# A change to a kernel

A Trainium2 kernel in Tile. Each change is traced through the code before it is run; then its result is given, and at the end why.

## The inputs

From the reference program:

~~~python
D_MODEL = 1024
BATCH = 1
SEQ = 1024
DEPTH = 1
HEAD_DIM = 64
N_ATTN_HEADS = 8
N_GMLP_GROUPS = 8
D_ATTN = N_ATTN_HEADS * HEAD_DIM
D_GMLP = N_GMLP_GROUPS * HEAD_DIM
D_MIX = D_ATTN + D_GMLP
D_IN = 3 * D_ATTN + 2 * D_GMLP
DILATIONS = ((128, 1), (512, 4), (2048, 16))
ROPE_THETA = 500000.0
ROPE_DIM = HEAD_DIM // 4
CHUNK = 128
D_FF = 2816
CONV_WIDTH = 3
D_PLE = 256
LN_EPS = 1e-5
ALPHA = (2.0 * DEPTH) ** 0.25
BETA = (8.0 * DEPTH) ** -0.25
NEG_INF = -1e30
kernel_name = "hybrid_dilated_attn_gmlp_deepnorm_layer"
_first_inputs = setup_inputs
_narrow_inputs = setup_inputs
~~~

The reference program's inputs, by name, type and shape:

~~~text
x: float32 [1, 1024, 1024]
p: float32 [1, 1, 1024, 256]
positions: int32 [1, 1024]
w_in: float32 [1, 1024, 2560]
ln_z_g: float32 [1, 512]
ln_z_b: float32 [1, 512]
w_s: float32 [1, 8, 128, 128]
b_s: float32 [1, 8, 128]
w_o: float32 [1, 1024, 1024]
ln1_g: float32 [1, 1024]
ln1_b: float32 [1, 1024]
w_ff_a: float32 [1, 1024, 2816]
w_ff_b: float32 [1, 1024, 2816]
conv_w: float32 [1, 3, 2816]
conv_b: float32 [1, 2816]
w_ff_down: float32 [1, 2816, 1024]
ln2_g: float32 [1, 1024]
ln2_b: float32 [1, 1024]
w_ple_gate: float32 [1, 1024, 1024]
b_ple_gate: float32 [1, 1024]
w_ple_in: float32 [1, 256, 1024]
ln3_g: float32 [1, 1024]
ln3_b: float32 [1, 1024]
~~~

## The kernel

This version passes the check below. Parts that the changes do not touch are left out, as marked.

~~~python
import collections
import math
from contextlib import ExitStack
import concourse.bass as bass
import concourse.tile as tile
from concourse import mybir
from concourse._compat import with_exitstack
import concourse._compat as _compat
def _warn_once_fixed(msg, *args, **kwargs):
    kwargs.pop("level", None)
    pass
_compat.warn_once_per_call_stack = _warn_once_fixed
_compat.log.warn_once_per_call_stack = _warn_once_fixed
try:
    import concourse.bass as _b
    _b.log.warn_once_per_call_stack = _warn_once_fixed
except Exception:
    pass
F32 = mybir.dt.float32
F32R = mybir.dt.float32r
I32 = mybir.dt.int32
AF = mybir.ActivationFunctionType
OP = mybir.AluOpType
PSUM = bass.MemoryType.PSUM
DRAM = bass.MemoryType.DRAM
S = 1024
DM = 1024
NT = S // 128
KB = DM // 128
H = 8
DH = 64
DFF = 2816
NF = DFF // 128
NG = NF // 2
DPLE = 256
ALPHA = 2.0 ** 0.25
EPS = 1e-5
NEG = -1e30
INV_FREQ = [1.0, 0.1939227432012558, 0.03760603070259094, 0.007292664609849453,
            0.0014142135623842478, 0.00027424818836152554, 5.3182957344688475e-05,
            1.0313385246263351e-05]
MAGIC = 12582912.0
TWO_PI = (6.28125, 0.0019350051879882812, 3.0199159819567e-07)
PI_CLAMP = 3.1415925
@with_exitstack
def hybrid_layer(ctx, tc, x, xT, pT, pos, w_in, ln_z_g, ln_z_b, w_sT, b_sT, w_o,
# ... lines 47 to 49 left out
    PE, ACT, DVE, POOL, SP = nc.tensor, nc.scalar, nc.vector, nc.gpsimd, nc.sync
    ctx.enter_context(tc.manual_schedule())
    consts = ctx.enter_context(tc.tile_pool(name="consts", bufs=1))
    pool = ctx.enter_context(tc.tile_pool(name="pool", bufs=1))
    small = ctx.enter_context(tc.tile_pool(name="small", bufs=2))
    dram = ctx.enter_context(tc.tile_pool(name="dram", bufs=1, space=DRAM))
    def big(shape, dt, name):
        return pool.tile(shape, dt, name=name, tag="L", bufs=3)
    def page(shape, dt, name):
        return pool.tile(shape, dt, name=name, tag="pg", bufs=24)
    def wpage(shape, dt, name):
        return pool.tile(shape, dt, name=name, tag="w", bufs=12)
    def rawpage(shape):
        return pool.tile(shape, F32, name="raw", tag="raw", bufs=2)
    psR = ctx.enter_context(tc.tile_pool(name="psR", bufs=1, space=PSUM, side="right"))
    psL, n_t, n_d = [], [0], [0]
    def psum_left(name):
        close_psum()
        cm = tc.tile_pool(name=name, bufs=2, space=PSUM)
        psL.extend([cm.__enter__(), cm])
    def close_psum():
        if psL:
            psL[1].__exit__(None, None, None)
            psL.clear()
    def ps1(tag):
        if tag == "T":
            tag = ("D1", "B", "B")[n_t[0] % 3]
            n_t[0] += 1
        if tag == "P":
            return psL[0].tile([128, 512], F32, name=tag, tag=tag, bufs=4)
        if tag in ("S", "O"):
            return psL[0].tile([128, 512], F32, name=tag, tag=tag, bufs=2)
        return psR.tile([128, 512], F32, name=tag, tag=tag, bufs=2 if tag == "B" else 1)
    def psA(name):
        return psL[0].tile([128, 1024], F32, name=name, tag="A", bufs=2)
    def psB(name):
        return ps1("B")
    def psD(name):
        n_d[0] += 1
        return ps1(f"D{(n_d[0] + 1) % 2}")
    def copy(eng, dst, src):
        if eng is ACT:
            ACT.activation(dst, src, AF.Copy)
        else:
            eng.tensor_copy(dst, src)
    def split(hi, lo, src, hi_eng=ACT, lo_eng=DVE):
        copy(hi_eng, hi, src)
        lo_eng.tensor_tensor(lo, src, hi.bitcast(F32), OP.subtract)
    def load_w(src, shape, name, hi_eng=ACT, lo_eng=POOL, parts=1, alloc=wpage):
        raw = rawpage(shape)
        hi = alloc(shape, F32R, name + "h")
        lo = alloc(shape, F32R, name + "l")
        n = shape[1] // parts
        for q in range(parts):
            SP.dma_start(raw[:, q * n:(q + 1) * n], src[:, q * n:(q + 1) * n])
        for q in range(parts):
            sl = slice(q * n, (q + 1) * n)
            split(hi[:, sl], lo[:, sl], raw[:, sl], hi_eng, lo_eng)
        return hi, lo
    def mm3(ps, sh, sl, mh, ml, first, last):
        PE.matmul(ps, sh, mh, start=first, stop=False)
        PE.matmul(ps, sh, ml, start=False, stop=False)
        PE.matmul(ps, sl, mh, start=False, stop=last)
    def bcast(dst, vec, n, eng=SP):
        eng.dma_start(dst, bass.AP(tensor=vec.tensor, offset=vec.offset, ap=[[0, 128], [1, n]]))
        return dst
    ctx.callback(close_psum)
    psum_left("psA1")
    ident = consts.tile([128, 128], F32, name="ident")
    mask = consts.tile([128, S], F32, name="mask")
    posi = consts.tile([128, NT], I32, name="posi")
    inv = consts.tile([128, 8], F32, name="inv")
    bs = consts.tile([128, H], F32, name="bs")
    cw = consts.tile([128, NF, 4], F32, name="cw")
    warm = wpage([128, 512], mybir.dt.bfloat16, "warm")
    DVE.memset(warm, 0.0)
    neghalf = consts.tile([128, 1], F32, name="neghalf")
    POOL.memset(neghalf, -0.5)
    negone = consts.tile([128, 2], F32, name="negone")
    POOL.memset(negone, -1.0)
    cos_t = consts.tile([128, NT, 8], F32, name="cos_t")
    sin_t = consts.tile([128, NT, 8], F32, name="sin_t")
    def ln_stats(src, n, eps=EPS):
        nch = n // 512
        st = small.tile([128, 2, 6], F32, name="st", bufs=2)
        for c in range(nch):
            DVE.bn_stats(st[:, c, :], src[:, c * 512:(c + 1) * 512])
        return ln_rs(st[:, 0:nch, :], eps)
    def ln_rs(st, eps):
        mv = small.tile([128, 2], F32, name="mv", bufs=3)
        DVE.bn_aggr(mv, st)
        rs = small.tile([128, 1], F32, name="rs", bufs=3)
        POOL.tensor_scalar(rs, mv[:, 1:2], eps, None, op0=OP.add)
        POOL.tensor_tensor(rs, rs, neghalf, OP.pow)
        return mv, rs
    def ln_dve(dst, src, mv, rs, g_bc, b_bc):
        DVE.scalar_tensor_tensor(dst, src, mv[:, 0:1], g_bc, op0=OP.subtract, op1=OP.mult)
        DVE.scalar_tensor_tensor(dst, dst, rs[:, 0:1], b_bc, op0=OP.mult, op1=OP.add)
    def ln_act_pool(dst, src, mv, rs, g_bc, b_bc):
        nb = small.tile([128, 1], F32, name="nb", bufs=2)
        DVE.scalar_tensor_tensor(nb, mv[:, 0:1], -1.0, rs, op0=OP.mult, op1=OP.mult)
        ACT.activation(dst, src, AF.Identity, bias=nb[:, 0:1], scale=rs[:, 0:1])
        POOL.tensor_tensor(dst, dst, g_bc, OP.mult)
        POOL.tensor_tensor(dst, dst, b_bc, OP.add)
    x1acc_d = dram.tile([NT, 128, DM], F32, name="x1acc_d")
    x1_d = dram.tile([NT, 128, DM], F32, name="x1_d")
    hid_d = dram.tile([NG, 128, 7, 512], F32, name="hid_d")
    xr, xh, xl, wr = {}, {}, {}, {}
    def load_x(kh, th, k):
        kk, c = divmod(k, 2)
        if c == 0:
            xr[kh, th, kk] = page([128, 2, 512], F32, "xr")
        SP.dma_start(xr[kh, th, kk][:, c, :], xT[kh, th, :, k, :])
    def load_win(g, kh, k):
        kk, c = divmod(k, 2)
        if c == 0:
            wr[g, kh, kk] = wpage([128, 2, 512], F32, "wr")
        SP.dma_start(wr[g, kh, kk][:, c, :], w_in[g, 2 * kh + kk, :, c, :])
    def blk4(d, a, b, k):
        return d[a, b, k // 2][:, k % 2, :]
    def split_x(kh, tp):
        h = xh[kh, tp] = page([128, 4, 256], F32R, "xh")
        l = xl[kh, tp] = page([128, 4, 256], F32R, "xl")
        for kk in range(2):
            src = xr[kh, tp // 2, kk][:, :, (tp % 2) * 256:(tp % 2 + 1) * 256]
            split(h[:, 2 * kk:2 * kk + 2], l[:, 2 * kk:2 * kk + 2], src, ACT, POOL)
    def xs(a, k, i):
        return a[k // 4, i // 2][:, k % 4, (i % 2) * 128:(i % 2 + 1) * 128]
    class Loader:
        def __init__(self, srcs, shape, name, lo_eng=POOL):
            self.srcs, self.shape, self.name, self.lo_eng = srcs, shape, name, lo_eng
            self.done = []
        def load(self, n=1):
            for _ in range(n):
                self.done.append(load_w(self.srcs[len(self.done)], self.shape, self.name, lo_eng=self.lo_eng))
        def __getitem__(self, k):
            return self.done[k]
    def group(g, lo_eng=DVE):
        return Loader([w_in[g, s] for s in range(4)], [128, 2, 512], "wi", lo_eng)
    for k in range(4):
        load_win(3, 0, k)
        load_x(0, 0, k)
    for k in range(4):
        load_win(3, 1, k)
        load_x(1, 0, k)
    for k in range(4):
        load_x(0, 1, k)
        load_x(1, 1, k)
        load_win(4, 0, k)
    for k in range(4):
        load_win(4, 1, k)
    gbz = page([128, 2, 512], F32, "gbz")
    bcast(gbz[:, 0, :], ln_z_g, 512)
    bcast(gbz[:, 1, :], ln_z_b, 512)
    SP.dma_start(ident, c_id)
    SP.dma_start(bs, b_sT)
    SP.dma_start(posi, pos)
    bcast(inv, c_inv, 8)
    SP.dma_start(cw, conv)
    SP.dma_start(mask, c_mask)
    wsr = rawpage([128, H, 128])
    SP.dma_start(wsr, w_sT)
    u = big([128, NT, 512], F32, "u")
    znh = big([128, NT, 512], F32R, "znh")
    znl = big([128, NT, 512], F32R, "znl")
    zb = [page([128, 2, 512], F32, "z") for _ in range(4)]
    ch, s3 = [], []
    aop, bop = {}, {}
    def in_quads(k):
        return ([blk4(xr, kh, th, k) for th, kh in ((0, 0), (0, 1), (1, 0), (1, 1))]
                + [blk4(wr, g, kh, k) for kh, g in ((0, 3), (0, 4), (1, 3), (1, 4))])
    def in_add(n):
        if n >= 28:
            return
        p, k = divmod(n, 4)
        a11, a12, a21, a22, b11, b12, b21, b22 = in_quads(k)
        if p == 2 and k % 2 == 0:
            ch.append(page([128, 2, 512], F32, "ch"))
        if p == 4 and k % 2 == 0:
            s3.append(rawpage([128, 2, 512]))
        c = ch[k // 2][:, k % 2, :] if p >= 2 else None
        if p == 2:
            POOL.tensor_tensor(c, a21, a22, OP.add)
            DVE.tensor_tensor(b11, b12, b11, OP.subtract)
        elif p == 3:
            POOL.tensor_tensor(c, c, a11, OP.subtract)
            DVE.tensor_tensor(b11, b22, b11, OP.subtract)
        elif p == 4:
            POOL.tensor_tensor(s3[k // 2][:, k % 2, :], a11, a21, OP.subtract)
            DVE.tensor_tensor(b12, b22, b12, OP.subtract)
        elif p == 5:
            POOL.tensor_tensor(b21, b21, b11, OP.subtract)
        elif p == 6:
            POOL.tensor_tensor(c, a12, c, OP.subtract)
    def in_prep(n):
        if n >= 28:
            return
        p, k = divmod(n, 4)
        a11, a12, a21, a22, b11, b12, b21, b22 = in_quads(k)
        c = ch[k // 2][:, k % 2, :] if p >= 2 else None
        d = s3[k // 2][:, k % 2, :] if p == 4 else None
        A = aop[n] = page([128, 2, 512], F32R, "aop")
        B = bop[n] = (wpage if n % 5 < 2 else page)([128, 2, 512], F32R, "bop")
        split(A[:, 0], A[:, 1], (a11, a12, c, c, d, a22, c)[p])
        split(B[:, 0], B[:, 1], (b11, b21, b11, b11, b12, b21, b22)[p], ACT, DVE if p < 2 else POOL)
    banks = {}
    def in_evac(p, t):
        b = banks[p][t]
        z0, z1, u0, u1 = zb[t // 2][:, t % 2, :], zb[2 + t // 2][:, t % 2, :], u[:, t, :], u[:, 4 + t, :]
        if p == 0:
            copy(ACT, z0, b)
        for q, dst, src in ((1, u0, z0), (2, z1, z0), (3, u1, z0), (3, z0, z1), (4, z1, z0), (4, u1, u1),
                            (5, u1, u1), (6, z0, z0)):
            if p == q:
                DVE.tensor_tensor(dst, src, b, OP.add)
        for q, dst in ((1, u0), (4, z1), (5, u1), (6, z0)):
            if p == q:
                ACT.activation(dst, dst, AF.Gelu)
        if p in (4, 6):
            z_new.append(t if p == 6 else 4 + t)
    z_new, z_prev = [], []
    def z_step():
        if z_prev:
            i, zz, stats = z_prev.pop()
            ln_dve(zz, zz, *stats, gbz[:, 0, :], gbz[:, 1, :])
            split(znh[:, i, :], znl[:, i, :], zz)
        if z_new:
            i = z_new.pop(0)
            zz = zb[i // 2][:, i % 2, :]
            z_prev.append((i, zz, ln_stats(zz, 512)))
    wt = psA("zA")
    for _ in range(10):
        PE.matmul(wt[:, 0:512], warm[:, 0:128], warm, start=True, stop=True)
    for n in range(4):
        in_prep(n)
    WOL = Loader([w_o[4 + k] for k in range(4)], [128, 1024], "wol", POOL)
    for n in range(28):
        p, k = divmod(n, 4)
        if k == 0:
            if p % 2 == 0:
                pa = [psA("zA"), psA("zA")]
                banks[p] = [pa[t // 2][:, (t % 2) * 512:(t % 2 + 1) * 512] for t in range(4)]
            else:
                banks[p] = [psB("zB"), psB("zB"), psD("zD"), psD("zD")]
        A, B = aop.pop(n), bop.pop(n)
        for t in range(4):
            ts = slice(t * 128, (t + 1) * 128)
            mm3(banks[p][t], A[:, 0, ts], A[:, 1, ts], B[:, 0], B[:, 1], k == 0, k == 3)
        if p:
            in_evac(p - 1, k)
        in_add(n + 5)
        in_prep(n + 4)
        if n == 8:
            POOL.affine_select(wsr, wsr, pattern=[[0, H], [1, 128]], compare_op=OP.is_ge, fill=0.0,
                               base=0, channel_multiplier=-1)
            wsh = wpage([128, H, 128], F32R, "wsh")
            wsl = wpage([128, H, 128], F32R, "wsl")
            split(wsh, wsl, wsr)
        if n > 20:
            z_step()
    for t in range(4):
        in_evac(6, t)
    z_step()
    def dense_pair(j, W, pa):
        for k in range(KB):
            mh = W[k // 2][0][:, k % 2, :]
            ml = W[k // 2][1][:, k % 2, :]
            for t in range(2):
                i = 2 * j + t
                mm3(pa[:, t * 512:(t + 1) * 512], xs(xh, k, i), xs(xl, k, i), mh, ml, k == 0, k == KB - 1)
            yield
    def run(gen):
        for _ in gen:
            pass
    def gmlp(ch):
        for g in range(H):
            ps = (psB if g % 2 else psD)("gps")[:, 0:256]
            psv = ps.rearrange("p (c d) -> p c d", c=4)
            cs, gs = slice(4 * ch, 4 * ch + 4), slice(g * 64, (g + 1) * 64)
            mm3(psv, wsh[:, g, :], wsl[:, g, :], znh[:, cs, gs], znl[:, cs, gs], True, True)
            uv = u[:, cs, gs]
            DVE.scalar_tensor_tensor(uv, psv, bs[:, g:g + 1], uv, op0=OP.add, op1=OP.mult)
            yield
    gms = {}
    def gm_T(i):
        gt = psB("gt")
        for k in range(4):
            PE.transpose(gt[:, k * 128:(k + 1) * 128], u[:, i, k * 128:(k + 1) * 128], ident)
        gm = page([128, 2, 512], F32R, "gm")
        split(gm[:, 0, :], gm[:, 1, :], gt)
        gms[i] = gm
    def wo_mm(ps, a, hf, WO):
        cs = slice(hf * 512, (hf + 1) * 512)
        for k in range(4):
            mm3(ps, a(0, k), a(1, k), WO[k][0][:, cs], WO[k][1][:, cs], k == 0, k == 3)
    Wv = group(2)
    Wv.load(1)
    xrs = {}
    def wo_low(i):
        gm = gms.pop(i)
        xr = page([128, DM], F32, "xres")
        ACT.dma_start(xr, x[i * 128:(i + 1) * 128, :])
        for hf in range(2):
            ps = psD("wops")
            wo_mm(ps, lambda hl, k: gm[:, hl, k * 128:(k + 1) * 128], hf, WOL)
            xsl = xr[:, hf * 512:(hf + 1) * 512]
            DVE.scalar_tensor_tensor(xsl, xsl, ALPHA, ps, op0=OP.mult, op1=OP.add)
        for q in list(xrs):
            ACT.dma_start(x1acc_d[q], xrs.pop(q))
        xrs[i] = xr
    run(gmlp(1))
    WOL.load(4)
    gm_T(4)
    gm_T(5)
    wo_order = [4, 5, 6, 7, 0, 1, 2, 3]
    for n, i in enumerate(wo_order):
        if n == 3:
            run(gmlp(0))
            gm_T(0)
            gm_T(1)
        wo_low(i)
        if n < 2 or 3 < n < 6:
            gm_T(wo_order[n + 2])
        if n < 2:
            z_step()
            z_step()
        if n == 4:
            Wv.load(1)
        split_x(n % 2, n // 2)
    Wv.load(2)
    for q in list(xrs):
        ACT.dma_start(x1acc_d[q], xrs.pop(q))
    rp = page([128, 3, NT, 8], F32, "rp")
    posf, ang, nn = rp[:, 0, 0, :], rp[:, 1], rp[:, 2]
    DVE.tensor_copy(posf, posi)
    DVE.tensor_tensor(ang, posf[:, :, None].to_broadcast([128, NT, 8]),
                      inv[:, None, :].to_broadcast([128, NT, 8]), OP.mult)
    for sc in (1024.0, 1.0):
        DVE.tensor_scalar(nn, ang, 1.0 / (2.0 * math.pi * sc), MAGIC, op0=OP.mult, op1=OP.add)
        DVE.tensor_scalar(nn, nn, -MAGIC, None, op0=OP.add)
        for cc in TWO_PI:
            DVE.scalar_tensor_tensor(ang, nn, -cc * sc, ang, op0=OP.mult, op1=OP.add)
    DVE.tensor_scalar(ang, ang, PI_CLAMP, -PI_CLAMP, op0=OP.min, op1=OP.max)
    ACT.activation(sin_t, ang, AF.Sin)
    DVE.tensor_scalar(nn, ang, -1.0, None, op0=OP.mult)
    DVE.tensor_tensor(nn, nn, ang, OP.max)
    DVE.tensor_scalar(nn, nn, -1.0, math.pi / 2, op0=OP.mult, op1=OP.add)
    ACT.activation(cos_t, nn, AF.Sin)
    KE = big([128, 4, S], F32R, "KE")
    KO = big([128, 4, S], F32R, "KO")
    VL = big([128, 4, H, 128], F32R, "VL")
    VP = {}
    def vs(kb):
        if kb < 4:
            return VL[:, kb]
        if kb not in VP:
            VP[kb] = page([128, H, 128], F32R, "VP")
        return VP[kb]
    W = Wv
    Wk = group(1)
    for j in range(4):
        pa = psA("vps")
        run(dense_pair(j, W, pa))
        if j == 1:
            Wk.load(2)
        if j == 3:
            Wk.load(2)
        for t in range(2):
            v = vs(2 * j + t)
            split(v[:, :, 0:64], v[:, :, 64:128], pa[:, t * 512:(t + 1) * 512].rearrange("p (h d) -> p h d", h=H))
    def rope(tok, j):
        tv = tok.rearrange("p a (h d) -> p a h d", h=H)
        cb = cos_t[:, 2 * j:2 * j + 2, None, :].to_broadcast([128, 2, H, 8])
        sb = sin_t[:, 2 * j:2 * j + 2, None, :].to_broadcast([128, 2, H, 8])
        r = page([128, 4, 2, H, 8], F32, "rt")
        x1 = tv[:, :, :, 0:8]
        x2 = tv[:, :, :, 8:16]
        POOL.tensor_tensor(r[:, 0], x1, cb, OP.mult)
        POOL.tensor_tensor(r[:, 1], x2, sb, OP.mult)
        POOL.tensor_tensor(r[:, 2], x2, cb, OP.mult)
        POOL.tensor_tensor(r[:, 3], x1, sb, OP.mult)
        POOL.tensor_tensor(x1, r[:, 0], r[:, 1], OP.subtract)
        POOL.tensor_tensor(x2, r[:, 2], r[:, 3], OP.add)
    def tok_T(tok, t, tag="B"):
        kt = ps1(tag)
        for k in range(4):
            PE.transpose(kt[:, k * 128:(k + 1) * 128], tok[:, t, k * 128:(k + 1) * 128], ident)
        return kt.rearrange("p (a b) -> p a b", a=4)
    def k_post(j, tok, t):
        kt = tok_T(tok, t)
        ts = slice((2 * j + t) * 128, (2 * j + t + 1) * 128)
        copy(ACT, KE[0:64, :, ts], kt[0:64])
        copy(ACT, KO[64:128, :, ts], kt[64:128])
        DVE.tensor_tensor(KE[64:128, :, ts], kt[0:64], KE[0:64, :, ts].bitcast(F32), OP.subtract)
        DVE.tensor_tensor(KO[0:64, :, ts], kt[64:128], KO[64:128, :, ts].bitcast(F32), OP.subtract)
    QE, QO, QL = {}, {}, {}
    def q_post(j, t):
        tok = q_toks[j]
        if t == 0:
            QE[j] = page([128, 4, 256], F32R, "qe")
            QO[j] = page([128, 4, 256], F32R, "qo")
            QL[j] = page([128, 4, 256], F32R, "ql")
        qe, qo, ql = QE[j], QO[j], QL[j]
        kt = tok_T(tok, t, "T")
        ts = slice(t * 128, (t + 1) * 128)
        copy(ACT, qe[0:64, :, ts], kt[0:64])
        copy(ACT, qo[64:128, :, ts], kt[64:128])
        copy(ACT, qo[0:64, :, ts], kt[64:128])
        def rest():
            copy(DVE, qe[64:128, :, ts], kt[0:64])
            DVE.tensor_tensor(ql[0:64, :, ts], kt[0:64], qe[0:64, :, ts].bitcast(F32), OP.subtract)
            DVE.tensor_tensor(ql[64:128, :, ts], kt[64:128], qo[64:128, :, ts].bitcast(F32), OP.subtract)
        return rest
    W = Wk
    Wq = group(0)
    post = None
    for j in range(4):
        pa = psA("kps")
        g = dense_pair(j, W, pa)
        if post is not None:
            for t in range(2):
                for _ in range(5 - 3 * t):
                    next(g)
                k_post(*post, t)
        run(g)
        if j == 1:
            Wq.load(2)
        if j == 3:
            Wq.load(2)
        tok = page([128, 2, 512], F32, "tok")
        ACT.activation(tok.rearrange("p a b -> p (a b)"), pa, AF.Copy)
        rope(tok, j)
        post = (j, tok)
    W = Wq
    q_toks = {}
    def q_dense(j):
        tok = page([128, 2, 512], F32, "tok")
        for t in range(2):
            ps = ps1("O") if j == 1 and t == 1 else ps1("D0")
            i = 2 * j + t
            for k in range(KB):
                mm3(ps, xs(xh, k, i), xs(xl, k, i), W[k // 2][0][:, k % 2, :], W[k // 2][1][:, k % 2, :],
                    k == 0, k == KB - 1)
                if k % 2 == 1 and k < KB - 1:
                    yield
            ACT.activation(tok[:, t, :], ps, AF.Copy, scale=0.125)
            yield
        rope(tok, j)
        q_toks[j] = tok
    pa = psA("qps")
    g = dense_pair(0, W, pa)
    for t in range(2):
        for _ in range(5 - 3 * t):
            next(g)
        k_post(*post, t)
    run(g)
    q_toks[0] = page([128, 2, 512], F32, "tok")
    ACT.activation(q_toks[0].rearrange("p a b -> p (a b)"), pa, AF.Copy, scale=0.125)
    rope(q_toks[0], 0)
    psum_left("psSO")
    WOU = []
    def load_wou():
        for k in range(4):
            raw = rawpage([128, DM])
            hi = wpage([128, DM], F32R, "wouh")
            lo = wpage([128, DM], F32R, "woul")
            WOU.append((hi, lo))
            SP.dma_start(raw, w_o[k])
            if k:
                yield
            for hf in range(2):
                cs = slice(hf * 512, (hf + 1) * 512)
                copy(ACT, hi[:, cs], raw[:, cs])
                yield
                POOL.tensor_tensor(lo[:, cs], raw[:, cs], hi[:, cs].bitcast(F32), OP.subtract)
            if k == 0:
                yield
    unit_state = {}
    mixes = {}
    def unit_PV(I, h, m, pt):
        st = unit_state[I, h]
        if m == 0:
            st["o"] = ps1("O")
        o = st["o"]
        for kb in (2 * m, 2 * m + 1):
            full = kb <= 2 * I
            src = (kb - 2 * m) * 256
            osl = o[:, 0:256] if full else o[:, 128:256]
            wd = 256 if full else 128
            v = vs(kb)[:, h, :]
            for hl in range(2):
                PE.matmul(osl, v, pt[:, hl, src:src + wd], start=kb == 0 and hl == 0,
                          stop=kb == 2 * I + 1 and hl == 1)
    def unit_out(I, h):
        st = unit_state.pop((I, h))
        o = st["o"]
        p, odd = divmod(h, 2)
        if h == 0:
            mixes[I] = wpage([128, 4, 256], F32, "mixf")
        r, r2 = (slice(64, 128), slice(0, 64)) if odd else (slice(0, 64), slice(64, 128))
        ot = small.tile([128, 256], F32, name="ot", bufs=1)
        copy(ACT, ot[r], o[r2, 0:256])
        mix = mixes[I][r, p, :]
        later.append(lambda: DVE.tensor_tensor(mix, o[r, 0:256], ot[r], OP.add))
    x1 = {}
    lnp = []
    def ln1_gen(i, quick):
        xr = x1[i]
        st = small.tile([128, 2, 6], F32, name="st", bufs=2)
        for c in range(2):
            DVE.bn_stats(st[:, c, :], xr[:, c * 512:(c + 1) * 512])
            if not quick:
                yield
        mv = small.tile([128, 2], F32, name="mv", bufs=3)
        DVE.bn_aggr(mv, st)
        rs = small.tile([128, 1], F32, name="rs", bufs=3)
        POOL.tensor_scalar(rs, mv[:, 1:2], EPS, None, op0=OP.add)
        POOL.tensor_tensor(rs, rs, neghalf, OP.pow)
        if quick:
            ln_dve(xr, xr, mv, rs, *lnp)
            SP.dma_start(x1_d[i], xr)
            return
        yield
        nb = small.tile([128, 1], F32, name="nb", bufs=2)
# ... lines 574 to 587 left out
    def advance():
        for g in list(sides):
            if next(g, "end") == "end":
                sides.remove(g)
    mix_hl = {}
    def mix_pages():
        return wpage([128, 4, 256], F32R, "mixh"), wpage([128, 4, 256], F32R, "mixl")
    def early_mix(I):
        mh, ml = mix_hl[I] = mix_pages()
        mf = mixes[I]
        copy(ACT, mh[:, 0:3], mf[:, 0:3])
        later.append(lambda: DVE.tensor_tensor(ml[:, 0:3], mf[:, 0:3], mh[:, 0:3].bitcast(F32), OP.subtract))
    def wo_up(I):
        if not lnp:
            lnp.append(bcast(page([128, DM], F32, "g1"), ln1_g, DM))
            lnp.append(bcast(page([128, DM], F32, "b1"), ln1_b, DM))
        mf = mixes.pop(I)
        mh, ml = mix_hl.pop(I, None) or mix_pages()
        for t in range(2):
            xr = x1[2 * I + t] = page([128, DM], F32, "x1")
            SP.dma_start(xr, x1acc_d[2 * I + t])
        for ps in ((slice(3, 4),) if I == 3 else (slice(0, 2), slice(2, 4))):
            copy(ACT, mh[:, ps], mf[:, ps])
            yield "stop"
            DVE.tensor_tensor(ml[:, ps], mf[:, ps], mh[:, ps].bitcast(F32), OP.subtract)
# ... lines 613 to 627 left out
    def s_chunks(I):
        out = []
        for part in range(2):
            n = (2 * I + part + 1) * 128
            out += [(part, c0, min(512, n - c0), c0 + 512 >= n) for c0 in range(0, n, 512)]
        return out
    def unit_S(I, h, chunk):
# ... lines 635 to 640 left out
        K = KO if odd else KE
        r = slice(64, 128) if odd else slice(0, 64)
        q_lo = QL[I][r, p, ts]
        if part == 0 and c0 == 0:
            st["den"] = small.tile([128, 2], F32, name="den", bufs=5)
            st["nmx"] = small.tile([128, 4], F32, name="nmx", bufs=5)
# ... lines 647 to 668 left out
        def ttr():
            DVE.tensor_tensor_reduce(dst, o, mask[:, m0:m0 + w_], op0=OP.add, op1=OP.min,
                                     accum_out=acc, scale=-1.0, scalar=prev)
        return ttr
    def unit_exp(I, h, part):
        st = unit_state[I, h]
        ACT.activation(st[part], st[part], AF.Exp, bias=st["m", part], scale=-1.0,
                       accum_out=st["den"][:, part:part + 1])
    def unit_norm(I, h):
        st = unit_state[I, h]
        rd = small.tile([128, 2], F32, name="rd", bufs=4)
        POOL.tensor_tensor(rd, st["den"], negone, OP.pow)
        for part in range(2):
            POOL.tensor_scalar(st[part], st[part], rd[:, part:part + 1], 1.0, op0=OP.mult, op1=OP.mult)
    def unit_T(I, h, m):
        st = unit_state[I, h]
        pp = ps1("T")
        blocks = [(0, 2 * m), (1, 2 * m)] + ([(0, 2 * m + 1)] if m < I else []) + [(1, 2 * m + 1)]
        for n, (part, kb) in enumerate(blocks):
            PE.transpose(pp[:, n * 128:(n + 1) * 128], st[part][:, kb * 128:(kb + 1) * 128], ident)
        w_ = len(blocks) * 128
        pt = page([128, 2, 512], F32R, "pt")
        copy(ACT, pt[:, 0, 0:w_], pp[:, 0:w_])
        later.append(lambda: DVE.tensor_tensor(pt[:, 1, 0:w_], pp[:, 0:w_], pt[:, 0, 0:w_].bitcast(F32),
                                               OP.subtract))
        return pt
# ... lines 695 to 699 left out
    def pump(k):
        for _ in range(k):
            while queue:
                r = next(queue[0], "end")
                if r != "end":
                    break
                queue.pop(0)
            if queue and r == "stop":
                return
    def attention(plan):
# ... lines 710 to 713 left out
        def flush(keep):
            while len(pending) > keep:
                a = pending.pop(0)
                unit_PV(*a)
                if a[2] == a[0]:
                    outs.append(a[:2])
        for n in range(-3, len(units)):
            if n in plan:
                plan[n]()
            news = []
            v = s_ptr
            if v < len(units) and v - n <= 3 and sum(pages_of[max(n, 0):v + 1]) <= 6:
                news = [(v, ch) for ch in s_chunks(units[v][0])]
                s_ptr += 1
            banks = units[n][0] + 1 if n >= 0 else 1
            for m in range(banks):
                take = -(-len(news) // (banks - m))
                ttrs = [unit_S(*units[v], ch) for v, ch in news[:take]]
                for f in ttrs + later:
# ... lines 733 to 737 left out
                for v, ch in news[:take]:
                    if ch[3]:
                        due.append((slot + 1, "e", lambda v=v, p=ch[0]: unit_exp(*units[v], p)))
                        if ch[0] == 1:
                            due.append((slot + 2, "n", lambda v=v: unit_norm(*units[v])))
                news = news[take:]
                if n >= 0:
# ... lines 745 to 748 left out
                if posts and slot >= posts[0][0] and posts[0][1] in q_toks:
                    later.append(q_post(*posts.pop(0)[1:]))
                pump(rate[0])
                for o in outs:
# ... lines 753 to 766 left out
    class XOp:
        def __init__(self, alloc):
            self.hl = alloc()
        def dst(self, hl, j):
            cs = slice(j * 128, (j + 1) * 128)
            if len(self.hl) == 1:
                return [(self.hl[0][:, hl, :, cs], slice(0, 4))]
            return [(self.hl[2 * hl + c][:, :, cs], slice(2 * c, 2 * c + 2)) for c in range(2)]
        def mov(self, hl, k):
            if len(self.hl) == 1:
                return self.hl[0][:, hl, k, :]
            return self.hl[2 * hl + k // 2][:, k % 2, :]
    def op_big():
        return [big([128, 2, 4, 512], F32R, "xop")]
    def op_pages(alloc):
        return lambda: [alloc([128, 2, 512], F32R, "xop") for _ in range(4)]
    op_alloc = {"B11": op_big, "B21": op_big, "T2": op_big, "B22": op_pages(wpage),
                "T3": op_pages(page), "T1": op_pages(page), "T4": op_pages(page)}
    xops, tc12, tc34 = {}, {}, {}
    def t_pair(eng, j):
        e, o = x1[2 * j], x1[2 * j + 1]
        t = tc12[j] = page([128, DM], F32, "tc12")
        eng.tensor_tensor(t[:, 0:512], o[:, 0:512], e[:, 0:512], OP.subtract)
        eng.tensor_tensor(t[:, 512:1024], o[:, 512:1024], t[:, 0:512], OP.subtract)
    def t_pair2(eng, j):
        o = x1[2 * j + 1]
        t = tc34[j] = page([128, DM], F32, "tc34")
        eng.tensor_tensor(t[:, 0:512], o[:, 512:1024], o[:, 0:512], OP.subtract)
    def t_pair3(eng, j):
        e, t = x1[2 * j], tc34[j]
        eng.tensor_tensor(t[:, 512:1024], e[:, 512:1024], tc12[j][:, 512:1024], OP.subtract)
    def op_src(op, j):
        if op == "B11":
            return x1[2 * j][:, 0:512]
        if op == "B21":
            return x1[2 * j][:, 512:1024]
        if op == "B22":
            return x1[2 * j + 1][:, 512:1024]
        t = tc12 if op in ("T1", "T2") else tc34
        return t[j][:, 0:512] if op in ("T1", "T3") else t[j][:, 512:1024]
    def op_T(op, j, tag="B", defer=False):
# ... lines 808 to 814 left out
        his, los = xops[op].dst(0, j), xops[op].dst(1, j)
        for hi, sl in his:
            copy(ACT, hi, pv[:, sl])
        def sub():
            for (hi, sl), (lo, _) in zip(his, los):
                DVE.tensor_tensor(lo, pv[:, sl], hi.bitcast(F32), OP.subtract)
        if defer:
            later.append(sub)
        else:
            sub()
    def xt_gen():
        for j in range(2):
            for op in ("B11", "B21"):
                op_T(op, j, tag="S", defer=True)
                yield "stop"
# ... lines 830 to 845 left out
    def at_12():
        pump(20)
        sides.append(wou)
    def at_17():
        while next(wou, "end") != "end":
            pass
        rate[0] = 2
        queue.append(wo_up(0))
    def at_20():
        queue.append(wo_up(1))
    def at_25():
        rate[0] = 1
        queue.append(wo_up(2))
    attention({12: at_12, 17: at_17, 20: at_20, 25: at_25,
               30: lambda: queue.append(xt_gen()), 31: lambda: early_mix(3)})
    pump(100)
    raws = {}
    def load_raw(w, g, e):
        src = w_a if w == 0 else w_b
        r = rawpage([128, DM]) if e == 0 else wpage([128, DM], F32, "wraw")
        SP.dma_start(r, src[2 * g + e])
        raws[w, e] = r
    SEQ = ("A11", "A12", "S2", "S3", "A22", "S1", "S4")
    XOPS = ("B11", "B21", "T2", "T3", "T4", "T1", "B22")
    wops, s24 = {}, {}
    LO, HI = slice(0, 512), slice(512, 1024)
    def prep_s(w, eng):
        r0, r1 = raws[w, 0], raws[w, 1]
        t = s24[w] = page([128, DM], F32, "s24")
        eng.tensor_tensor(r0[:, LO], r0[:, LO], r1[:, LO], OP.subtract)
        eng.tensor_tensor(t[:, LO], r1[:, HI], r0[:, LO], OP.subtract)
    def prep(q, alloc=None, eng=POOL):
# ... lines 878 to 881 left out
        op = SEQ[p]
        alloc = alloc or wpage
        r0, r1 = raws[w, 0], raws.get((w, 1))
        if op == "S2":
# ... lines 886 to 892 left out
        t = alloc([128, 2, 4, 128], F32R, "wop")
        split(t[:, 0].rearrange("p a b -> p (a b)"), t[:, 1].rearrange("p a b -> p (a b)"), src[0][:, src[1]],
              ACT, eng)
        wops[q] = t
# ... lines 897 to 901 left out
    def eo(t, e):
        return t.rearrange("p (j e c) -> p e j c", e=2, c=128)[:, e]
    def blk(t):
        return t.rearrange("p (j c) -> p j c", c=128)
    def product(q, cs=slice(0, 512)):
        g, r = divmod(q, 14)
        p, w = divmod(r, 2)
        tag = ("P", "P") if p % 2 == 0 else (("D0", "D1") if g == 0 or p == 3 else ("B", "B"))
        if cs.start == 0:
            banks[p, w] = ps1(tag[w])
        bank = banks[p, w]
        t, x = wops[q], xops[XOPS[p]]
        if cs.stop == 512:
            del wops[q]
        for k in range(4):
            mm3(bank[:, cs], t[:, 0, k, :], t[:, 1, k, :], x.mov(0, k)[:, cs], x.mov(1, k)[:, cs], k == 0, k == 3)
    def evac(q):
# ... lines 919 to 926 left out
        c0, c1 = ctile[g, w, 0], ctile.get((g, w, 1))
        bank = blk(banks.pop((p, w)))
        if p == 0:
            copy(ACT, eo(c0, 0), bank)
        if p == 2:
            DVE.tensor_tensor(eo(c0, 1), eo(c0, 0), bank, OP.add)
            DVE.tensor_tensor(eo(c0, 0), eo(c0, 0), blk(banks.pop((1, w))), OP.add)
        if p == 3:
            DVE.tensor_tensor(eo(c1, 1), eo(c0, 1), bank, OP.add)
# ... lines 936 to 942 left out
    def conv1(g, e):
        f = 2 * g + e
        c = ctile.pop((g, 0, e))
        t = tt[g, e] = page([128, S], F32, "ht")
        ACT.activation(t, c, AF.Identity, bias=cw[:, f, 3:4], scale=cw[:, f, 2:3])
        DVE.scalar_tensor_tensor(t[:, 1:S], c[:, 0:S - 1], cw[:, f, 1:2], t[:, 1:S], op0=OP.mult, op1=OP.add)
        DVE.scalar_tensor_tensor(t[:, 2:S], c[:, 0:S - 2], cw[:, f, 0:1], t[:, 2:S], op0=OP.mult, op1=OP.add)
    def conv2(g, e):
        ACT.activation(tt[g, e], tt[g, e], AF.Gelu)
    def conv3(g, e):
        POOL.tensor_tensor(tt[g, e], tt[g, e], ctile[g, 1, e], OP.mult)
    def hid_out(g):
        t0, t1 = tt.pop((g, 0)), tt.pop((g, 1))
        c0, c1 = ctile.pop((g, 1, 0)), ctile.pop((g, 1, 1))
        DVE.tensor_tensor(blk(c0[:, LO]), eo(t0, 0), eo(t0, 1), OP.subtract)
        DVE.tensor_tensor(blk(c0[:, HI]), eo(t1, 1), blk(c0[:, LO]), OP.subtract)
# ... lines 959 to 966 left out
    HIDX = {"A11": 0, "A12": 1, "A22": 2, "S3": 3, "S2": 4, "S4": 5, "S1": 6}
# ... lines 968 to 1000 left out
    DSEQ = ("A11", "A12", "S2", "S4", "S3", "S1", "A22")
    wd0, wd1 = [], []
    aops, bops, araw = {}, {}, {}
    def load_wd0(q):
        wd0.append(big([128, 4, DM], F32, "wd0"))
        for g in range(4 * q, min(4 * q + 4, NG)):
            SP.dma_start(wd0[q][:, g % 4, :], w_down[2 * g])
    def load_wd1(n):
        for g in range(len(wd1), min(len(wd1) + n, NG)):
            wd1.append(page([128, DM], F32, "wd1"))
            SP.dma_start(wd1[g], w_down[2 * g + 1])
    def load_x1(n):
        for i in order[len(x1r):len(x1r) + n]:
            x1r.append(i)
            x1[i] = page([128, DM], F32, "x1r")
            SP.dma_start(x1[i], x1_d[i])
# ... lines 1017 to 1019 left out
    def fetch():
        if not starts:
            return
        p, g = starts.pop(0)
        m = min(2, NG - g)
        r = rawpage([128, 2, 512])
        SP.dma_start(r[:, 0:m, :], hid_d[g:g + m].rearrange("g p o n -> p g o n")[:, :, HIDX[DSEQ[p]], :])
        for c in range(m):
            araw[p * NG + g + c] = r
    def prep_down(n):
        if n >= 7 * NG:
            return
        p, g = divmod(n, NG)
        ra = araw.pop(n)[:, g % 2, :]
        A = aops[n] = wpage([128, 2, 512], F32R, "aop")
        split(A[:, 0], A[:, 1], ra, ACT, POOL)
        if g % 2 or g == NG - 1:
            fetch()
# ... lines 1038 to 1041 left out
        if p == 2:
            DVE.tensor_tensor(b11, b12, b11, OP.subtract)
            src = wpage([128, 512], F32, "t2")
            DVE.tensor_tensor(src, b22, b11, OP.subtract)
            DVE.tensor_tensor(b21, b21, src, OP.subtract)
# ... lines 1047 to 1051 left out
        B = bops[n] = wpage([128, 2, 512], F32R, "bop")
        split(B[:, 0], B[:, 1], src)
    swap = {2: lambda: load_wd0(0), 3: lambda: (fetch(), fetch()), 4: lambda: load_wd0(1),
            6: lambda: load_wd0(2), 9: lambda: load_wd1(2), 11: lambda: prep_down(0), 12: lambda: load_wd1(2),
            13: lambda: prep_down(1)}
    first = {1: "T2 3", 2: "B22 0", 3: "T3 0 T3 1", 4: "T3 2 T3 3", 5: "T4 0 T4 1", 6: "T4 2 T4 3",
             7: "T1 0 T1 1", 8: "T1 2 T1 3", 9: "B22 1 B22 2", 10: "B22 3"}
    todo = collections.defaultdict(list)
    LOOK = 5
    for q in range(NG * 14):
# ... lines 1062 to 1069 left out
        if 0 < q < 5:
            t_pair3(POOL, q - 1)
        a = first.get(q, "").split()
        for op, j in zip(a[::2], a[1::2]):
            op_T(op, int(j))
        for f, *a in todo.pop(q, ()):
            f(*a)
        if q + LOOK >= 4:
# ... lines 1078 to 1085 left out
    DEST = [[(0, 0), (0, 1), (1, 1), (1, 0)], [(0, 0)], [(0, 1), (1, 1), (1, 0)], [(0, 1)], [(1, 1), (1, 0)],
# ... lines 1087 to 1089 left out
    def evac_down(e, hf, j, bank):
        d = x1[2 * j + e][:, HI if hf else LO]
        if (e, hf, j) in touched:
            DVE.tensor_tensor(d, d, bank, OP.add)
        else:
            touched.add((e, hf, j))
            DVE.scalar_tensor_tensor(d, d, ALPHA, bank, op0=OP.mult, op1=OP.add)
    def drain(k):
        for _ in range(min(k, len(evq))):
            evac_down(*evq.pop(0))
    def down_product(p, hook=None):
        tags = ("B", "B", "D0", "D1") if p in (1, 3, 5) else ("P",) * 4
        bank = [ps1(t) for t in tags]
        for g in range(NG):
            n = p * NG + g
            A, B = aops.pop(n), bops.pop(n)
# ... lines 1106 to 1108 left out
            if n == 0:
                evac(14 * NG - 1)
            for f, *a in todo.pop(14 * NG + n, ()):
                f(*a)
            prep_down(n + 2)
# ... lines 1114 to 1126 left out
    def load_gate(k):
        graw[k] = page([128, DM], F32, "graw")
        SP.dma_start(graw[k], w_gate[k])
    def split_gate(k):
        if wgh[k // 4] is None:
            wgh[k // 4] = big([128, 4, DM], F32R, "wgh")
        if k == 0:
            wgl0.append(big([128, 4, DM], F32R, "wgl0"))
        hi = wgh[k // 4][:, k % 4, :]
        lo = wgl0[0][:, k, :] if k < 4 else wpage([128, DM], F32R, "wgl")
        split(hi, lo, graw.pop(k), ACT, DVE if k % 2 else POOL)
        wg[k] = (hi, lo)
    plraw, pl = [], []
    def load_ple(k):
        plraw.append(page([128, DM], F32, "plraw"))
        SP.dma_start(plraw[-1], w_ple[k] if k < 2 else pT[k - 2])
    def split_ple():
        hi, lo = page([128, DM], F32R, "plh"), page([128, DM], F32R, "pll")
        split(hi, lo, plraw.pop(0), ACT, POOL)
        pl.append((hi, lo))
    g2 = bcast(page([128, DM], F32, "g2"), ln2_g, DM, SP)
    b2 = bcast(page([128, DM], F32, "b2"), ln2_b, DM, SP)
    x2T = {}
    def x2_T(i, split_banks=False):
# ... lines 1151 to 1159 left out
        if split_banks:
            for c in range(2):
                split(x2h[:, 4 * c:4 * c + 4, :], x2l[:, 4 * c:4 * c + 4, :],
                      pts[c].rearrange("p (a b) -> p a b", a=4))
        else:
            split(x2h, x2l, pt.rearrange("p (a b) -> p a b", a=KB))
        x2T[i] = (x2h, x2l)
    def gate(i, nxt, mid):
        x2h, x2l = x2T.pop(i)
        ts = slice(i * 128, (i + 1) * 128)
        last = nxt is None
        th = page([128, DM], F32, "th")
        pieces = [slice(0, 512), slice(512, 768), slice(768, 1024)] if last else [slice(0, 512), slice(512, 1024)]
        st = small.tile([128, 3, 6], F32, name="st3", bufs=1)
        for n, cs in enumerate(pieces):
# ... lines 1175 to 1191 left out
            DVE.bn_stats(st[:, n, :], t)
        mv, rs = ln_rs(st[:, 0:len(pieces), :], 4.0 * EPS)
        if not last:
            ln_act_pool(th, th, mv, rs, g3, b3)
# ... lines 1196 to 1206 left out
    def ln2(i):
        mv, rs = ln_stats(x1[i], DM)
        return lambda: ln_dve(x1[i], x1[i], mv, rs, g2, b2)
    rests = []
    def hook5(g):
        for k, a, b in ((4, 1, 3), (5, 2, 4), (6, 3, 5), (7, 4, 6), (0, 6, 8), (1, 7, 9), (2, 8, 10), (3, 9, 11)):
            if g == a:
                load_gate(k)
            if g == b:
                split_gate(k)
    def hook6(g):
# ... lines 1218 to 1227 left out
        if g in (2, 4, 6):
            rests.pop()()
        if g == 8:
            x2_T(0, True)
# ... lines 1232 to 1236 left out
    psum_left("psA3")
    g3 = bcast(rawpage([128, DM]), ln3_g, DM)
    b3 = bcast(rawpage([128, DM]), ln3_b, DM)
    for n, i in enumerate(order):
        nxt = order[n + 1] if n + 1 < NT else None
        gate(i, nxt, ln2(order[n + 3]) if n + 3 < NT else None)
def kernel(**inputs):
# ... lines 1244 to 1257 left out
    lay["b_sT"] = a["b_s"][0].T
    lay["w_o"] = a["w_o"][0].reshape(8, 128, DM)
    lay["ln1_g"] = a["ln1_g"][0]
    lay["ln1_b"] = a["ln1_b"][0]
# ... lines 1262 to 1284 left out
    for name, v in lay.items():
        v = np.ascontiguousarray(v)
        arrays[f"in_{name}_dram"] = v
        args[name] = nc.dram_tensor(f"in_{name}_dram", v.shape, mybir.dt.from_np(v.dtype),
                                    kind="ExternalInput").ap()
    args["out"] = nc.dram_tensor("out_0_dram", (S, DM), F32, kind="ExternalOutput").ap()
# ... lines 1291 to 1295 left out
~~~

## The check

Each version is built for the chip and then run in the instruction-level simulator with its race detector on. The run must end, and the outputs must be finite and agree with the reference within bounds. A version can fail by a data race, a semaphore race, a deadlock, NaN or inf, wrong values, a read of memory that it has not written, or a refusal by the build. The simulator fills memory that was never written with NaN and refuses most reads of bytes that still belong to an earlier tile. Tile gives a tile its slot at its first write; tiles of one tag take their slots in the order in which the code first writes them, while other ready work may be reordered; a deadlock over slots is found when the kernel is built.

## Change 1, to the kernel above

~~~diff
--- before.py
+++ after.py
@@ -267,22 +267,32 @@
                 ACT.activation(dst, dst, AF.Gelu)
         if p in (4, 6):
             z_new.append(t if p == 6 else 4 + t)
-    z_new, z_prev = [], []
+    z_new, z_mid, z_lo = [], [], []
     def z_step():
-        if z_prev:
-            i, zz, stats = z_prev.pop()
+        if z_lo:
+            z_lo.pop(0)()
+        if z_mid:
+            i, zz, stats = z_mid.pop(0)
             ln_dve(zz, zz, *stats, gbz[:, 0, :], gbz[:, 1, :])
-            split(znh[:, i, :], znl[:, i, :], zz)
+            copy(ACT, znh[:, i, :], zz)
+            z_lo.append(lambda: DVE.tensor_tensor(znl[:, i, :], zz, znh[:, i, :].bitcast(F32), OP.subtract))
         if z_new:
             i = z_new.pop(0)
             zz = zb[i // 2][:, i % 2, :]
-            z_prev.append((i, zz, ln_stats(zz, 512)))
+            z_mid.append((i, zz, ln_stats(zz, 512)))
     wt = psA("zA")
     for _ in range(10):
         PE.matmul(wt[:, 0:512], warm[:, 0:128], warm, start=True, stop=True)
     for n in range(4):
         in_prep(n)
-    WOL = Loader([w_o[4 + k] for k in range(4)], [128, 1024], "wol", POOL)
+    WOL, wol_raw = [], []
+    def load_wol():
+        wol_raw.append(rawpage([128, DM]))
+        SP.dma_start(wol_raw[-1], w_o[4 + len(WOL) + len(wol_raw) - 1])
+    def split_wol():
+        hi, lo = wpage([128, DM], F32R, "wolh"), wpage([128, DM], F32R, "woll")
+        split(hi, lo, wol_raw.pop(0), ACT, POOL)
+        WOL.append((hi, lo))
     for n in range(28):
         p, k = divmod(n, 4)
         if k == 0:
@@ -307,9 +317,10 @@
             split(wsh, wsl, wsr)
         if n > 20:
             z_step()
-    for t in range(4):
-        in_evac(6, t)
-    z_step()
+        if n in (20, 21, 24, 26):
+            load_wol()
+        if n in (23, 25, 26, 27):
+            split_wol()
     def dense_pair(j, W, pa):
         for k in range(KB):
             mh = W[k // 2][0][:, k % 2, :]
@@ -357,9 +368,12 @@
         for q in list(xrs):
             ACT.dma_start(x1acc_d[q], xrs.pop(q))
         xrs[i] = xr
+    z_step()
+    z_step()
     run(gmlp(1))
-    WOL.load(4)
     gm_T(4)
+    for t in range(4):
+        in_evac(6, t)
     gm_T(5)
     wo_order = [4, 5, 6, 7, 0, 1, 2, 3]
     for n, i in enumerate(wo_order):
@@ -370,7 +384,7 @@
         wo_low(i)
         if n < 2 or 3 < n < 6:
             gm_T(wo_order[n + 2])
-        if n < 2:
+        if n < 3:
             z_step()
             z_step()
         if n == 4:
~~~

### Trace

1. The hunks, in order.
 - `z_step`: `z_prev` becomes `z_mid` and `z_lo`. The `znl` subtraction is put in a lambda that the next call runs. Touches `znh`, `znl` (tag "L", [128, 8, 512]), `zb`, `gbz`.
 - `WOL` becomes a list, filled by `load_wol` (tag "raw", bufs 2) and `split_wol` (tag "w", bufs 12).
 - In the loop of 28, `load_wol` runs at n = 20, 21, 24, 26 and `split_wol` at n = 23, 25, 26, 27. The four `in_evac(6, t)` and one `z_step` after the loop are removed.
 - Before `run(gmlp(1))` come two `z_step()`. `WOL.load(4)` goes. The `in_evac(6, t)` calls move behind `gm_T(4)`.
 - In the `wo_order` loop, `z_step` pairs run for n < 3 instead of n < 2.

2. The WOL index, `4 + len(WOL) + len(wol_raw) - 1`. At n = 20 the lengths after the append are 0 and 1, giving block 4. At n = 21: 0 and 2, block 5. After the split at n = 23: 1 and 1. At n = 24: 1 and 2, block 6. After n = 25: 2 and 1. At n = 26: 2 and 2, block 7. The splits at 26 and 27 take blocks 6 and 7. `WOL[k]` is thus `w_o[4 + k]` for k = 0 to 3, and `wo_mm` indexes `WO[k][0]` on tuples `(hi, lo)`. The names and shapes agree.

3. Can the raw slots (2) lock? The order of first writes is `wsr`, `s3[0]` (`in_add(16)`, n = 11), `s3[1]` (`in_add(18)`, n = 13), then four raws, then `Wv.load(1)`. `wsr` is last read at n = 8. `s3` is last read by `in_prep(19)` at n = 15. Raw 2 at n = 24 reuses raw 0, split at n = 23. Raw 3 at n = 26 reuses raw 1, split at n = 25. `Wv`'s raw reuses raw 2, split at n = 26. Each reuse follows its release in code order, so no cycle arises.

4. The "w" slots (12) at n = 23. The call `in_prep(n + 4)` with n = 23 is `in_prep(27)` and stands before `split_wol()`, so all eight `wr` pages have had their last reads traced. `bop` entries use "w" where n % 5 < 2: of those still alive, 25 and 26. With `wsh`, `wsl` and eight WOL pages that makes 12 at most. `Wv.load(1)` then adds two after `bop[25]` and `bop[26]` were consumed by matmuls, again 12. The second `Wv.load(1)` stands at n == 4 of `wo_order`, after `gmlp(0)` at n == 3 released `wsh` and `wsl`. No shortage is found.

5. PSUM for the moved `in_evac(6, t)`. `banks[6]` has p even, so it is two `psA` tiles of tag "A". `gmlp(1)` takes `psB`/`psD`, and `gm_T(4)` takes `psB`. `banks[5]` was evacuated at n = 24 to 27 through `in_evac(p - 1, k)`. The next "A" tile is in the V loop, after the moved calls. `in_evac(6, t)` touches only `z0` and appends `t` to `z_new`, so `gmlp(1)` and `gm_T(4)` do not depend on it. This order is sound.

6. The `z_step` counts. `in_evac(4, k)` runs at n = 20 to 23 and appends 4, 5, 6, 7. Calls start at n = 21 (`if n > 20`). Call 1 takes 4 from `z_new`; calls 2, 3, 4 each normalise one and take one; call 5 (n = 25) normalises 7; call 6 (n = 26) runs its low half. Seven calls in the loop and two more cover this. For 0 to 3, six calls are needed and n < 3 gives six, ahead of `run(gmlp(0))` at n == 3. The count itself suffices.

7. What does the deferred lambda subtract? The line is `z_lo.append(lambda: DVE.tensor_tensor(znl[:, i, :], zz, znh[:, i, :].bitcast(F32), OP.subtract))`. `i` and `zz` are locals of `z_step` and are not bound as default arguments, unlike `lambda v=v` in `attention`. A Python closure looks them up when it runs. After the append, the same call may execute `i = z_new.pop(0)` and `zz = zb[i // 2][:, i % 2, :]`, which rebind those same variables. Does that happen before the lambda runs? The trips answer it.

8. The calls by hand:
 - n = 21: `z_new` is [4, 5]. `z_lo` and `z_mid` are empty. i = 4; `z_mid` is [4].
 - n = 22: 6 is appended, so `z_new` is [5, 6]. `z_mid` gives 4: `ln_dve` on z4, `copy(ACT, znh[:, 4, :], zz)`, lambda appended. Then `z_new` gives 5, so the captured i becomes 5 and zz becomes z5.
 - n = 23: 7 is appended. `z_lo.pop(0)()` runs first and issues znl[5] = z5 - znh[5]. Only afterwards in this call does `z_mid` give 5 and `copy(ACT, znh[:, 5, :], zz)` get issued.
 - n = 24: the lambda from n = 23 now holds 6 and reads `znh[:, 6, :]`, again ahead of its copy.
 - n = 25: the lambda from n = 24 holds 7 and reads `znh[:, 7, :]` ahead of its copy. Then `z_mid` gives 7; `z_new` is empty, so this lambda keeps i = 7.
 - n = 26: znl[7] is recomputed correctly.

9. Who writes `znh[:, 5, :]` before the read at n = 23? The only writer of `znh` is the `copy(ACT, ...)` in `z_step`, and up to then it has written slice 4 alone. `znh` is one of the first three "L" tiles (`u`, `znh`, `znl`, with bufs=3), so no earlier tile has filled those bytes. The subtract is traced before the copy of slice 5, so the dependency between them is a write after a read: Tile makes the copy wait for the read, and cannot turn it round. The DVE instruction therefore reads never-written bytes on every schedule.

10. What follows from that. znl[5] and znl[6] would be computed from never-written bytes and are not rewritten, since no later lambda holds 5 or 6. znl[7] is overwritten by the good one. znl[4] is never written at all: the lambda meant for it addressed 5. `gmlp(1)` with ch = 1 takes `znl[:, cs, gs]`, cs = 4 to 8, as a moving operand in `mm3`, so another unwritten read stands there. Tiles 0 to 3 repeat the pattern, with znl[0] unwritten.

11. The remaining operands. `copy(ACT, znh...)` is an activation from SBUF F32 to an SBUF F32R page, the form `split` uses. `split_wol` puts the high half on ACT and the low half on POOL, all in SBUF, as the replaced loader did. `load_wol` moves [128, 1024] from `w_o[4 + k]`, whose layout is `reshape(8, 128, DM)`. Nothing further shows.

12. Weighing. Slots, banks, indices and call counts hold, so the build is expected to finish. The first fault is certain: the deferred subtraction at n = 23 reads `znh[:, 5, :]` before anything has written it, because the lambda sees the rebound `i` and `zz`. The unwritten znl[4] in `gmlp(1)` comes later and from the same cause. The forecast is a failure by a read of never-written memory, with NaN as the rival name for the same event.

Verdict before the run: it reads memory that it has not written, or goes out of bounds (chance of passing: 2 in 100).

### Result

The version read memory that it had not written, or went out of bounds.

~~~text
RuntimeError: Attempt to read data for sbuf tensor znh_151 (id: 36) accessed memory that's uninitialized
~~~

## Trying a fix

Steps 7 to 9 found this. The message's tensor `znh_151` (id 36) fits the read of `znh[:, 5, :]` at n = 23; it prints no slice. The repair freezes `i` and `zz` when the lambda is made. The other printed deferred lambdas rebind nothing they use.

~~~diff
--- before.py
+++ after.py
@@ -276,5 +276,5 @@
             ln_dve(zz, zz, *stats, gbz[:, 0, :], gbz[:, 1, :])
             copy(ACT, znh[:, i, :], zz)
-            z_lo.append(lambda: DVE.tensor_tensor(znl[:, i, :], zz, znh[:, i, :].bitcast(F32), OP.subtract))
+            z_lo.append(lambda i=i, zz=zz: DVE.tensor_tensor(znl[:, i, :], zz, znh[:, i, :].bitcast(F32), OP.subtract))
         if z_new:
             i = z_new.pop(0)
~~~

Default arguments keep the index and page of the copied tile, so each subtraction follows its own copy and all eight `znl` slices are written before `gmlp` reads them: 4 to 7 by n = 26, 0 to 3 by `wo_order` n = 2. No tile or slot is added, and the failing version already got past the build. A fault hidden behind the first read, such as one in the moved evacuations, remains the small risk. Chance of passing: 93 in 100.

The patched version passed the check.

The pass confirms the late lookup of `i` and `zz` and finds no second fault in the moved lines; the patched version was not run on a chip. The patch cures the fault and adds no order beyond each subtraction following its own copy. Nothing of the change is given up. Renaming the pair under `if z_new:` would serve too.

## Why change 1 failed

The rule is Python's, seen in the code: a lambda looks up its enclosing function's locals when it runs. Before the change `split` ran at once, ahead of any rebinding.

A chip would be harmed: by the code, `znl[:, 5, :]` and `znl[:, 6, :]` would hold z minus whatever lay in SBUF, and `znl[:, 4, :]` would never be written, yet `gmlp(1)` multiplies with all of them (not run).

The trace in hindsight. The forecast before the first run was right. Steps 7 and 8 decided it, by asking whether `i` is rebound before the lambda runs and following n = 21 to 26.



The unwritten read of `znl[:, 4, :]` in `gmlp(1)` is gone too in the patched version. That version's pass also bears out, in the simulator, what steps 3 to 6 concluded on slots, banks and call counts.

To carry over. When an operation is deferred into a lambda, check whether the enclosing function rebinds any captured name after the lambda is made and before it runs, and trace which tile it then addresses.
